# A change to a kernel

A Trainium2 kernel in raw Bass. Each change is traced through the code before it is run; then its result is given, and at the end why.

## The inputs

From the reference program:

~~~python
D_MODEL = 1024
BATCH = 1
SEQ = 128
DEPTH = 2
DEC_BATCH = 1
DEC_SEQ = 256
PAST_LEN = 128
GRID_W = 64
ROPE_BASE = 10000.0
NORM_EPS = 1e-6
N_EVEN = (DEPTH + 1) // 2
N_ODD = DEPTH // 2
D_HALF = D_MODEL // 2
A_HEAD = 64
A_HEADS = D_HALF // A_HEAD
A_DECAY_LORA = 64
A_ICLR_LORA = 64
A_GATE_LORA = 128
GN_EPS = 64e-5
CONV_W = 3
C_HEADS = 8
C_HD = D_MODEL // C_HEADS // 2
Q_BLOCK = 128
P_HEADS = 8
P_NKEYS = 128
P_EXPERTS = P_NKEYS * P_NKEYS
P_QDIM = 256
P_TOPK = 16
P_BLOCK = 128
EVEN_SPLITS = [D_HALF, D_HALF, D_HALF, A_DECAY_LORA, A_ICLR_LORA, A_GATE_LORA, D_HALF, D_HALF, D_HALF]
EVEN_IN = 3 * D_HALF + A_DECAY_LORA + A_ICLR_LORA + A_GATE_LORA + 3 * D_HALF
ODD_IN = 3 * D_MODEL
kernel_name = "hybrid_rwkv7_shortconv_diffattn_peer_dit_step"
~~~

The reference program's inputs, by name, type and shape:

~~~text
x_prompt: float32 [1, 128, 1024]
x_sample: float32 [1, 256, 1024]
c: float32 [1, 1024]
state_rwkv: float32 [1, 1, 2, 8, 64, 64]
cache_k: float32 [1, 1, 128, 8, 2, 64]
cache_v: float32 [1, 1, 128, 8, 128]
c_ctx: float32 [1024]
w_ada: float32 [2, 1024, 6144]
b_ada: float32 [2, 6144]
norm_mix: float32 [2, 1024]
norm_ffn: float32 [2, 1024]
w_in_even: float32 [1, 1024, 3328]
rwkv_w0: float32 [1, 2, 512]
rwkv_w_up: float32 [1, 2, 64, 512]
rwkv_a0: float32 [1, 2, 512]
rwkv_a_up: float32 [1, 2, 64, 512]
rwkv_g_up: float32 [1, 128, 512]
rwkv_k_k: float32 [1, 512]
rwkv_k_a: float32 [1, 512]
rwkv_r_k: float32 [1, 8, 64]
rwkv_ln_g: float32 [1, 512]
rwkv_ln_b: float32 [1, 512]
conv_w: float32 [1, 3, 512]
w_out_even: float32 [1, 1024, 1024]
w_in_odd: float32 [1, 1024, 3072]
diff_lam: float32 [1, 4, 64]
diff_subln: float32 [1, 128]
w_out_odd: float32 [1, 1024, 1024]
peer_w_q: float32 [2, 1024, 2048]
peer_sub_keys: float32 [2, 8, 2, 128, 128]
peer_u: float32 [2, 16384, 1024]
peer_v: float32 [2, 16384, 1024]
final_norm: float32 [1024]
~~~

## The kernel

This version passes the check below. Parts that the changes do not touch are left out, as marked.

~~~python
import math
from contextlib import ExitStack
import concourse.bass as bass
from concourse import mybir
F32 = mybir.dt.float32
F32R = mybir.dt.float32r
U32 = mybir.dt.uint32
BF16 = mybir.dt.bfloat16
ALU = mybir.AluOpType
ACT = mybir.ActivationFunctionType
AX_X = mybir.AxisListType.X
P = 128
D = 1024
DC = D // P
NT = 3
T = NT * P
# ... lines 17 to 19 left out
NF = 4
RING = 4
WB = 4
UNROLL = 8
# ... lines 24 to 28 left out
NORM_EPS = 1e-6
# ... lines 30 to 47 stand in the diff
CONST = {n: i for i, n in enumerate(["ident", "ones", "head_ones", "iota", "rot", "upper", "lower", "upper_eq",
                                     "lower_eq"])}
N_CONST = len(CONST)
def stage_tiles(layer):
    out, at = {}, 0
    for name, of, n in STREAM:
        if of == layer:
# ... lines 55 to 60 stand in the diff
        if name == "peer":
            kinds += ["u"] * NJ + ["v"] * NJ
        else:
            kinds += ["p" if name in ("mix_in", "query") else "d"] * n
# ... lines 65 to 75 left out
LOOK = 18
# ... lines 77 to 79 left out
def bc(ap, axis, n):
    a = ap.unsqueeze(axis)
    shape = list(a.shape)
    shape[axis] = n
    return a.broadcast_to(shape)
def build(nc, A):
    with ExitStack() as ctx:
        def sb(name, shape, dt=F32):
            return ctx.enter_context(nc.sbuf_tensor(name, shape, dt))
        def sb_at(name, shape, base, at, dt=F32R):
            return nc.alloc_sbuf_tensor_at(name, shape, dt, offset=base + 4 * at)
        def sem(name):
            return ctx.enter_context(nc.semaphore(name))
        ps = ctx.enter_context(nc.psum_tensor("ps", [P, 8, 512], F32))
        x = sb("x", [P, NT, D])
        ring = sb("ring", [P, RING, D])
        const = sb("const", [P, N_CONST, P])
        feats = sb("feats", [P, N_FEAT])
        silu_c = sb("silu_c", [P, DC, 2])
# ... lines 99 to 112 left out
        ident, ones, head_ones, iota, rot = (const[:, CONST[n], :] for n in ("ident", "ones", "head_ones", "iota", "rot"))
        def cm(name):
            return const[:, CONST[name], :]
        def ft(name, i=0, n=1):
            return feats[:, FEAT[name] + i:FEAT[name] + i + n]
        def area(at, *dims):
            n = 1
            for d_ in dims:
                n *= d_
            ap = arena[:, at:at + n]
            if len(dims) == 2:
                ap = ap.rearrange("p (a b) -> p a b", a=dims[0])
            elif len(dims) == 3:
                ap = ap.rearrange("p (a b c) -> p a b c", a=dims[0], b=dims[1])
            elif len(dims) == 4:
                ap = ap.rearrange("p (a b c d) -> p a b c d", a=dims[0], b=dims[1], c=dims[2])
            return ap
# ... lines 130 to 134 left out
        KAP, BET, GAM, RHO = range(4)
# ... lines 136 to 141 left out
        rows = area(29440, 3, 512)
# ... lines 143 to 149 stand in the diff
        qs = xn[:, :, :].rearrange("p a b -> p (a b)")[:, 0:1536].rearrange("p (f t) -> p f t", f=NF)
        ql = xn[:, :, :].rearrange("p a b -> p (a b)")[:, 1536:3072].rearrange("p (f t) -> p f t", f=NF)
        lvl = gate_bc[:, :, :].rearrange("p a b -> p (a b)")[:, 0:2 * LEVELS * P].rearrange("p (d l m) -> p d l m", d=2, l=LEVELS)
        half = [stat[:, 12 * d:12 * d + 12] for d in range(2)]
# ... lines 154 to 163 left out
        s0 = xn[:, :, :].rearrange("p a b -> p (a b)")[:, 0:512].rearrange("p (d f v) -> p d f v", d=2, f=NF)
# ... lines 165 to 183 left out
        onehot = [area(1024 * k, 2, 4, P) for k in range(4)]
# ... lines 185 to 187 left out
        pick = area(8192 + LOOK * 64, LOOK * 64).bitcast(BF16).rearrange("p (u m) -> p u m", u=LOOK)
# ... lines 189 to 193 left out
        selT = area(24576, 3, P)
        SM = 24960
# ... lines 196 to 210 left out
        sel3 = area(SM + 1544, 3, 128)
# ... lines 212 to 214 left out
        landed = [sem(f"weight_landed{i}") for i in range(RING)]
        multiplied = sem("multiplied")
        hi_ready = sem("hi_ready")
        lo_ready = {k: sem(f"lo_ready_{k}") for k in "puv"}
        h32_ready = sem("h32_ready")
# ... lines 220 to 225 stand in the diff
        silu_ready = sem("silu_ready")
        mods_ready = sem("mods_ready")
        ada_row_ready = sem("ada_row_ready")
        ada_cols_ready = sem("ada_cols_ready")
# ... lines 230 to 254 left out
        gn_ready = sem("gn_ready")
# ... lines 256 to 290 left out
        selT_taken = sem("selT_taken")
# ... lines 292 to 294 left out
        g_taken = sem("g_taken")
# ... lines 296 to 302 left out
        def mix_y(layer):
            return proj[:, YT_EVEN:YT_EVEN + DC, :] if layer == 0 else yT_odd
# ... lines 305 to 315 stand in the diff
                        return
                    kind, n = TILES[g - RING]
                    sp.wait_ge(multiplied if kind == "d" else lo_ready[kind], (g - RING if kind == "d" else n) + 1)
                    return
                kind, n1 = TILES[g + step - RING]
# ... lines 321 to 324 left out
                sp.wait_ge(multiplied if kind == "d" else lo_ready[kind], it * inc + (value[0] - inc + 1))
            def stream(g0, turns, parts):
                step = len(parts)
                def turn(i):
                    for k, (src, at, inc) in enumerate(parts):
                        g = g0 + k
                        if isinstance(i, int):
                            slot_free(g)
                            tile = src[at]
                        else:
                            slot_free(g, i, step, turns)
                            tile = src[bass.ds(i * inc + at, 1)].rearrange("a p n -> (a p) n")
                        sp.dma_start(ring[:, g % RING, :], tile).then_inc(landed[g % RING], 16)
                turn(0)
                if turns > 1:
                    with sp.Fori(1, turns) as i:
                        turn(i)
            def load_all(src, g0, n):
                turns = n // RING
                first = 0
                for m in range(1, turns):
                    if TILES[g0 + m * RING - RING][0] == TILES[g0 + m * RING - 1][0]:
                        first = m
                        break
                for m in range(first):
                    stream(g0 + m * RING, 1, [(src, m * RING + k, 0) for k in range(RING)])
                stream(g0 + first * RING, turns - first, [(src, first * RING + k, RING) for k in range(RING)])
                for k in range(turns * RING, n):
                    stream(g0 + k, 1, [(src, k, 0)])
# ... lines 354 to 364 stand in the diff
                    load_all(A["mix_v1"], at["mix_in"] + 16, 8)
                load_all(A[f"mix_out{layer}"], at["mix_out"], 8)
                load_all(A[f"query{layer}"], at["query"], 16)
                g0 = at["peer"]
                u, v = A[f"u{layer}"], A[f"v{layer}"]
# ... lines 370 to 376 left out
                load_all(v[RING:NJ], g0 + NJ + RING, NJ - RING)
        @block.tensor
        def _(pe):
            def tile_landed(g0, k, it=0):
# ... lines 381 to 407 stand in the diff
                inc = sum(x == kind for x, _ in TILES[g:g + step]) if step else 0
                pe.wait_ge(lo_ready[kind], (n + 1) + it * inc)
                return w_hi[:, g % WB, :], w_lo[:, g % WB, :]
            def by_hT(out, w):
                hi, lo = (x.rearrange("p (c n) -> p c n", c=DC) for x in w)
                for c in range(DC):
                    pe.matmul(out, hi[:, c, :], hT_hi[:, c, :], start=(c == 0), stop=False)
                    pe.matmul(out, hi[:, c, :], hT_lo[:, c, :], start=False, stop=False)
                    mm = pe.matmul(out, lo[:, c, :], hT_hi[:, c, :], start=False, stop=(c == DC - 1))
# ... lines 417 to 423 stand in the diff
                        for c in range(4):
                            mm = pe.transpose(ps[:, 2 * t + hf, c * P:(c + 1) * P],
                                              xn[:, t, (4 * hf + c) * P:(4 * hf + c + 1) * P], ident)
# ... lines 427 to 429 left out
            def project(g0, count, base, rotated=0):
                for n in range(count):
# ... lines 432 to 434 left out
                    by_hT(ps[:, n % 4, 0:T], w).then_inc(multiplied, 1)
# ... lines 436 to 444 left out
            def row_project_hT(g0):
                for nb in range(2):
                    for q in range(4):
                        hi, lo = (y.rearrange("p (c n) -> p c n", c=2) for y in split_landed(g0, nb * 4 + q))
# ... lines 449 to 455 left out
                        mm.then_inc(multiplied, 1)
            def row_project(g0, act):
                for nb in range(2):
                    for q in range(4):
                        g = g0 + nb * 4 + q
                        pe.wait_ge(landed[g % RING], 16 * (g // RING + 1))
# ... lines 462 to 467 left out
                        mm.then_inc(multiplied, 1)
# ... lines 469 to 475 left out
            def rwkv_prep():
# ... lines 477 to 491 left out
                for f in range(NF):
# ... lines 493 to 500 stand in the diff
                n = [0]
                def open_bank(need=None):
                    w = max(n[0] - 5, 0 if need is None else need + 1)
                    if w > 0:
                        pe.wait_ge(fill_taken, w)
# ... lines 506 to 513 stand in the diff
                        b = open_bank()
                        for f in range(NF):
                            mm = pe.transpose(ps[:, b, f * P:(f + 1) * P], src[:, f, ts], ident)
# ... lines 517 to 519 left out
                    for l_, r_ in ((BET, KAP), (KAP, BET), (GAM, KAP), (BET, RHO), (GAM, RHO)):
                        for hf in range(2):
                            b = open_bank()
                            for h4 in range(4):
                                f, kp = head(h4, hf)
# ... lines 525 to 530 stand in the diff
                        p_at = n[0]
# ... lines 532 to 560 left out
                    for hf in range(2):
                        b = open_bank(last_x[1] if hf == 0 else None)
                        for h4 in range(4):
# ... lines 564 to 566 left out
                            if t > 0:
                                pe.matmul(o, dv[kp, KAP, f, ts], zst[d][kp, f, :], start=True, stop=False)
# ... lines 569 to 579 stand in the diff
                        o = ps[kp, b, f * P:(f + 1) * P]
                        hs = slice(h * HD, (h + 1) * HD)
                        if t > 0:
                            pe.matmul(o, zst[d][kp, f, :], dv[kp, RHO, f, ts], start=True, stop=False)
# ... lines 584 to 589 stand in the diff
                            f, kp = head(h // 2, h % 2)
# ... lines 591 to 595 left out
            def group_norm():
                pe.wait_ge(gn_in, 1)
                for f in range(NF):
                    pe.matmul(ps[:, f, 0:T], head_ones, oT[:, f, :], start=True, stop=True).then_inc(gn_ready, 1)
                pe.wait_ge(gn_in, 2)
# ... lines 601 to 607 stand in the diff
                for hf in range(2):
                    for c in range(4):
                        mm = pe.transpose(ps[:, 6 + hf, c * P:(c + 1) * P], qk[:, 8 + 4 * hf + c, 0:P], ident)
# ... lines 611 to 663 left out
            def peer(layer):
# ... lines 665 to 678 left out
                def u_tile(k):
# ... lines 680 to 682 left out
                    by_hT(ps[:, 6 + k % 2, 0:T], w).then_inc(multiplied, 1)
                def chosen_T(t):
# ... lines 685 to 699 stand in the diff
                    for t in range(NT):
# ... lines 701 to 707 left out
                pe.wait_ge(g_taken, 96 * (layer + 1))
                pe.wait_ge(selT_taken, NT * (layer + 1))
                def v_tile(g, n, it=0, step=0, first=False, last=False):
                    hi, lo = split_landed(g, 0, it, UNROLL if step else 0)
# ... lines 712 to 718 left out
                    mm.then_inc(multiplied, 1)
# ... lines 720 to 729 left out
            for layer in range(2):
                at = stage_tiles(layer)
# ... lines 732 to 738 stand in the diff
                    pe.wait_ge(proj_taken, 26)
# ... lines 740 to 756 left out
        def _(act):
            order = [0]
            def chained(ins):
                order[0] += 1
                ins.then_inc(act_order, 1)
                act.wait_ge(act_order, order[0])
            def high(g, it=0, step=0):
                act.wait_ge(landed[g % RING], 16 * (g // RING + 1) + it * (16 * step // RING))
# ... lines 765 to 776 stand in the diff
                        act.wait_ge(x_in, 32)
# ... lines 778 to 781 left out
                    act.activation(norm_std[:, col:col + 1], norm_ss[:, col:col + 1], ACT.Sqrt, scale=1.0 / D,
# ... lines 783 to 789 stand in the diff
                    act.wait_ge(xT_ready, 6 * n + 2 * t + 1)
# ... lines 791 to 796 left out
                    act.activation(hT_hi[:, 0:4, t * P:(t + 1) * P], hT32[:, 0:4, t * P:(t + 1) * P], ACT.Copy).then_inc(hT_by_act, 1)
            def take_projection(g0, count, dst, total):
                for n in range(WB):
                    high(g0 + n)
                for n in range(count):
                    act.wait_ge(multiplied, g0 + n + 1)
                    if n + WB < total:
                        high(g0 + n + WB)
                    act.activation(dst[:, n, :], ps[:, n % 4, 0:T], ACT.Copy).then_inc(proj_taken, 1)
            def rwkv_prep():
# ... lines 807 to 809 left out
                for m in range(20):
# ... lines 811 to 814 left out
                    if m < 16:
                        act.activation([lam, aa][wa][d][:, f, :], ps[:, m % 4, 0:T], ACT.Sigmoid,
                                       bias=ft(["w0", "a0"][wa], 4 * d + f)).then_inc(lora_taken, 1)
                    else:
                        act.activation(gT[:, f, :], ps[:, m % 4, 0:T], ACT.Copy).then_inc(lora_taken, 1)
                for f in range(NF):
# ... lines 821 to 839 stand in the diff
                        high(stage_tiles(1)["mix_in"] + m)
                    act.wait_ge(multiplied, stage_tiles(1)["mix_in"] + 16 + 4 * (n // 3) + 4)
                    act.activation(vrow[:, n % 3, 512 * (n // 3):512 * (n // 3) + 512], ps[:, n, :], ACT.Copy).then_inc(v_taken, 1)
                for hf in range(2):
                    act.wait_ge(krow_ps, hf + 1)
                    act.activation(krow[:, hf * 512:(hf + 1) * 512], ps[:, 6 + hf, :], ACT.Copy).then_inc(krow_ready, 1)
# ... lines 846 to 857 left out
                for n in range(24):
# ... lines 859 to 862 left out
                    act.activation(pT[:, n % 2, 0:nb, :], ps[:, 4 + n % 2, 0:nb * P].rearrange("p (a b) -> p a b", a=nb),
                                   ACT.Copy).then_inc(pT_taken, 1)
# ... lines 865 to 867 left out
                act.activation(oss, oss, ACT.Sqrt, scale=1.0 / P, bias=ft("eps", 0)).then_inc(on_root, 1)
# ... lines 869 to 874 left out
            def peer(layer):
                at = stage_tiles(layer)["peer"]
                for t in range(NT):
                    for b in range(4):
                        act.wait_ge(scores_ready, 12 * layer + 4 * t + b + 1)
                        act.activation(sc[t][:, 4 * b:4 * b + 4, :], ps[:, b, :].rearrange("p (a b) -> p a b", a=4),
                                       ACT.Copy).then_inc(scores_taken, 1)
# ... lines 882 to 888 left out
                def take_group(t, n):
                    b, q, k = (n // 4) % 2, n % 4, n % 4
                    done = 4 * NT * layer + 4 * t + n // 8
                    if q == 0 and done:
# ... lines 893 to 899 stand in the diff
                for k in range(NJ):
# ... lines 901 to 905 left out
                    act.wait_ge(multiplied, at + k + 1)
# ... lines 907 to 922 left out
                def high_in(j, r):
                    g = g0 + j
                    act.wait_ge(landed[g % RING], 16 * (g // RING + 1) + r * (16 * 2 * GJ // RING))
                    act.wait_ge(multiplied, (g - WB + 1) + r * 2 * GJ)
                    act.activation(w_hi[:, g % WB, :], ring[:, g % RING, :], ACT.Copy).then_inc(hi_ready, 1)
                for i in range(ASLOTS):
                    act.wait_ge(act_stored[i], 16 * (NJ * (layer + 1) // ASLOTS))
                with act.Fori(0, NJ // (2 * GJ) - 1) as r:
                    for b in range(2):
                        for k in range(GJ):
                            high_in(WB + GJ * b + k, r)
                        act.wait_ge(ga_f32, (NJ * layer + GJ * (b + 1)) + r * 2 * GJ)
# ... lines 935 to 947 stand in the diff
                    rwkv_prep()
                    group_norm()
                else:
                    take_projection(at["mix_in"], 16, qk, 24)
# ... lines 952 to 958 left out
        def _(dve):
            order = [0]
            def chained(ins):
                order[0] += 1
                ins.then_inc(dve_order, 1)
# ... lines 964 to 979 stand in the diff
                for t in range(NT):
# ... lines 981 to 989 left out
# ... lines 990 to 996 stand in the diff
                    dve.wait_ge(xT_ready, 6 * n + 2 * t + 2)
                    for c in range(4):
                        ins = dve.tensor_scalar(hT32[:, 4 + c, t * P:(t + 1) * P], ps[:, 2 * t + 1, c * P:(c + 1) * P],
                                                mod_scale[:, layer, w, 4 + c, COND[t]:COND[t] + 1],
                                                mods[:, layer, 24 * w + 4 + c, COND[t]:COND[t] + 1], ALU.mult, ALU.add)
# ... lines 1002 to 1019 left out
            def residual(n, bank, ready):
                dve.wait_ge(gate_taken, 4 * (n + 1))
                for nb in range(2):
                    dve.wait_ge(multiplied, ready[nb])
                    for t in range(NT):
# ... lines 1025 to 1029 left out
                        tt(x[:, t, cols], x[:, t, cols], tmp, ALU.add).then_inc(x_updated, 1)
# ... lines 1031 to 1039 left out
                    ins = dve.tensor_scalar(y[:, f, :], z[:, f, :], ft("conv", 4 + f), None, ALU.mult)
# ... lines 1041 to 1046 left out
                            ins = dve.scalar_tensor_tensor(out, src, ft("conv", w + f), out, ALU.mult, ALU.add)
                    chained(ins)
                tt(proj[:, BG:BG + NF, :], proj[:, BG:BG + NF, :], y, ALU.mult).then_inc(conv_done, 1)
            def rwkv_prep():
# ... lines 1051 to 1060 left out
                for d in range(2):
# ... lines 1062 to 1071 left out
                    dve.tensor_copy(nil, half[d][:, 0:1]).then_inc(q_ready, 1)
# ... lines 1073 to 1085 left out
                    chained(tt(dv[:, KAP], dv[:, KAP], kk, ALU.mult))
                chained(tt(qs, kdsum, proj[:, R_:R_ + NF, :], ALU.mult))
# ... lines 1088 to 1093 stand in the diff
                dve.wait_ge(lora_taken, 20)
                ins.then_inc(prep_done, 1)
            def rwkv_units():
# ... lines 1097 to 1101 left out
                    return ps[:, b, :]
# ... lines 1103 to 1108 stand in the diff
                        dve.tensor_copy(rows[:, w, :], filled()).then_inc(fill_taken, 1)
                    for hf in range(2):
                        b = four(filled())
                        chained(tt(mat[:, hf, ATM], b, bc(cm(strict_T), 1, 4), ALU.mult))
                        chained(tt(mat[:, hf, XTM], mat[:, hf, ATM], bc(lvl[:, 1 - d, 0, :], 1, 4), ALU.mult))
                        tt(mat[:, hf, XTM], bc(ident, 1, 4), mat[:, hf, XTM], ALU.subtract).then_inc(fill_taken, 1)
                    for hf in range(2):
                        b = four(filled())
                        chained(tt(mat[:, hf, XM], b, bc(lvl[:, d, 0, :], 1, 4), ALU.mult))
                        tt(mat[:, hf, XM], bc(ident, 1, 4), mat[:, hf, XM], ALU.subtract).then_inc(fill_taken, 1)
                    for which, mask in ((AKM, strict_T), (RBM, incl), (RGM, incl)):
                        for hf in range(2):
                            tt(mat[:, hf, which], four(filled()), bc(cm(mask), 1, 4), ALU.mult).then_inc(fill_taken, 1)
                    for lv in range(1, LEVELS):
                        for hf in range(2):
                            tt(mat[:, hf, PM], four(filled()), bc(lvl[:, d, lv, :], 1, 4), ALU.mult).then_inc(fill_taken, 1)
# ... lines 1125 to 1138 left out
                    else:
                        tt(ot, ot, y, ALU.add).then_inc(fill_taken, 1)
                    if q < 4:
                        s = filled()[:, 0:NF * HD].rearrange("p (f v) -> p f v", f=NF)
                        g = dec[d].rearrange("p (f t) -> p f t", t=NT)
                        if q < 2:
                            dve.tensor_tensor(zst[d], s, bc(g[:, :, t], 2, HD), ALU.mult).then_inc(fill_taken, 1)
# ... lines 1146 to 1149 left out
                            tt(zst[d], s0[:, d], bc(g[:, :, t1], 2, HD), ALU.mult).then_inc(state_ready, 1)
# ... lines 1151 to 1192 left out
                chained(dve.tensor_scalar(lamc[:, 3:4], ft("subln"), 1.0 - LAM_INIT, None, ALU.mult))
# ... lines 1194 to 1229 left out
            def rank(layer, t, lows):
                s = sc[t]
                for r in range(2):
                    lo = slice(8 * r, 8 * r + 8)
# ... lines 1234 to 1259 left out
                for r in range(2):
                    lo = slice(8 * r, 8 * r + 8)
# ... lines 1262 to 1273 left out
                tt(tv, tv, bc(gsum[:, 1, :], 2, TOPK), ALU.subtract).then_inc(gexp_in, 1)
# ... lines 1275 to 1283 left out
                for w, n in ((0, LOOK), (1, TOPK)):
                    lows(1)
                    m = eq[:, 0:n, :]
# ... lines 1287 to 1300 stand in the diff
                    k, g = n % 4, 96 * layer + GROUPS * t + n
                    if g >= 4:
                        dve.wait_ge(g_ready, g - 3)
                    tt(onehot[k][:, 0], bc(iota, 1, 4), bc(selT[:, 0, 4 * n:4 * n + 4], 2, P), ALU.is_equal)
# ... lines 1305 to 1311 left out
            def peer(layer):
# ... lines 1313 to 1331 left out
                def gated(j, r):
# ... lines 1333 to 1342 left out
                    dve.wait_ge(multiplied, (g - 1) + r * 2 * GJ)
# ... lines 1344 to 1346 left out
                    tt(ga_lo[:, k % 2, :], ga[:, k % 2, :], ga_hi[:, k % 2, :].bitcast(F32), ALU.subtract).then_inc(ga_ready, 1)
# ... lines 1348 to 1354 stand in the diff
                at = stage_tiles(layer)
                normalise(2 * layer)
                if layer == 0:
                    modulation(0)
# ... lines 1359 to 1363 left out
                if layer == 0:
                    short_conv()
# ... lines 1366 to 1372 stand in the diff
                mo = at["mix_out"]
# ... lines 1374 to 1381 left out
                residual(2 * layer + 1, lambda nb, t: 2 * t + nb, (end, end))
# ... lines 1383 to 1388 stand in the diff
            pool.dma_start(scan_mask, A["scan_mask"]).then_inc(lora_in, 16)
            pool.wait_ge(prep_done, 1)
            pool.dma_start(s0, A["state"]).then_inc(state_in, 16)
            for d in range(2):
                pool.wait_ge(state_ready, d + 1)
                pool.dma_start(A["out_state"][d], sfin[:, d]).then_inc(outs_done, 16)
            pool.wait_ge(hT_by_dve, 2 * NT)
            pool.dma_start(skT, A["keys"][0]).then_inc(keys_in, 16)
            pool.wait_ge(x_updated, 12)
            pool.dma_start(ckT, A["cache_kT"]).then_inc(caches_in, 16)
            pool.dma_start(cv, A["cache_v"]).then_inc(caches_in, 16)
            pool.dma_start(ropec, A["rope"]).then_inc(caches_in, 16)
            pool.dma_start(lamv, A["diff_lam"].partition_broadcast(P)).then_inc(caches_in, 16)
            pool.wait_ge(krow_ready, 2)
            pool.dma_start(A["out_k"], krow).then_inc(outs_done, 16)
            pool.wait_ge(v_taken, 6)
            pool.dma_start(A["out_v"], vrow[:, 0, :]).then_inc(outs_done, 16)
            pool.wait_ge(outs_done, 64)
            pool.wait_ge(hT_by_dve, 4 * NT)
            pool.dma_start(skT, A["keys"][1]).then_inc(keys_in, 16)
            pool.wait_ge(x_updated, 19)
            pool.dma_start(fin_g, A["final_norm"].partition_broadcast(P)).then_inc(fin_in, 16)
            pool.wait_ge(xn_ready, NT * 4 + 1)
            pool.dma_start(A["y_prompt"], xn[:, 0, :]).then_inc(outs_done, 16)
            pool.wait_ge(xn_ready, NT * 4 + 3)
            pool.dma_start(A["y_sample"].rearrange("(t p) d -> p t d", p=P), xn[:, 1:3, :]).then_inc(outs_done, 16)
            pool.wait_ge(outs_done, 96)
def kernel(**inputs):
# ... lines 1417 to 1429 left out
    cond = np.stack([z["c_ctx"], z["c"][0]])
    b_ada = z["b_ada"].reshape(2, 48, P).transpose(2, 0, 1).reshape(P, 96)
# ... lines 1432 to 1438 stand in the diff
    eye = np.eye(P, dtype=np.float32)
    rot = np.zeros((P, P), np.float32)
# ... lines 1441 to 1446 left out
    consts = {"ident": eye, "ones": np.ones((P, P), np.float32),
              "head_ones": (a[:, None] // HD == a[None, :] // HD).astype(np.float32),
              "iota": np.tile(a.astype(np.float32), (P, 1)), "rot": rot, "upper": up, "lower": up.T,
# ... lines 1450 to 1477 left out
    for layer in range(2):
# ... lines 1479 to 1488 left out
    A = {}
    for k, v in arr.items():
        A[k] = nc.dram_tensor(f"in_{k}", v.shape, mybir.dt.from_np(v.dtype), kind="ExternalInput").ap()
    outs = {"y_prompt": (P, D), "y_sample": (2 * P, D), "out_state": (2, P, NF, HD), "out_k": (P, D), "out_v": (P, D)}
    for k, shape in outs.items():
        A[k] = nc.dram_tensor(k, shape, F32, kind="ExternalOutput").ap()
# ... lines 1495 to 1500 left out
~~~

## The check

Each version is built for the chip and then run in the instruction-level simulator with its race detector on. The run must end, and the outputs must be finite and agree with the reference within bounds. A version can fail by a data race, a semaphore race, a deadlock, NaN or inf, wrong values, a read of memory that it has not written, or a refusal by the build. The simulator fills memory that was never written with NaN and refuses most reads of bytes that still belong to an earlier tile.

## Change 1, to the kernel above

~~~diff
--- before.py
+++ after.py
@@ -30,18 +30,20 @@
 GN_EPS = 64e-5
 LAM_INIT = 0.8 - 0.6 * math.exp(-0.3)
 N_MIX_IN = [26, 24]
-STREAM = [("ada", 0, 48), ("mix_in", 0, N_MIX_IN[0]), ("ada", 1, 48), ("mix_out", 0, 8), ("query", 0, 16),
+STREAM = [("ada_mix", 0, 16), ("mix_in", 0, N_MIX_IN[0]), ("ada_rest", 0, 32), ("ada", 1, 48), ("mix_out", 0, 8), ("query", 0, 16),
           ("peer", 0, 2 * NJ), ("mix_in", 1, N_MIX_IN[1]), ("mix_out", 1, 8), ("query", 1, 16), ("peer", 1, 2 * NJ)]
 ADA_BLOCKS = 12
-ADA1_EARLY = 9
+ADA_PREP = 12
+ADA_UNITS = 21
+ADA_END = 24
+UNIT_TILES = [8, 8, 8, 4, 4, 4]
 LEVELS = 7
-N_PARAM_LOADS = 3
 UNITS = [(0, 0), (1, 0), (0, 1), (1, 2), (0, 2), (1, 1)]
 N_FILLS = len(UNITS) * (3 + 10 + 6 * (LEVELS - 2) + 4 + 4) + 4
 FEAT = {}
 _at = 0
 for _name, _n in [("w0", 8), ("a0", 8), ("k_k", 4), ("k_a", 4), ("r_k", 4), ("ln_g", 4), ("ln_b", 4),
-                  ("conv", 12), ("norm_mix", 16), ("norm_ffn", 16), ("b_ada", 96), ("cond", 16), ("subln", 1), ("eps", 2)]:
+                  ("conv", 12), ("norm_mix", 16), ("norm_ffn", 16), ("b_ada", 96), ("cond", 16), ("subln", 1), ("eps", 2), ("fold", 2)]:
     FEAT[_name] = _at
     _at += _n
 N_FEAT = _at
@@ -55,6 +57,14 @@
             out[name] = at
         at += n
     return out
+def ada_tile_at(s, k):
+    layer, q = divmod(s, ADA_BLOCKS)
+    at = stage_tiles(layer)
+    if layer:
+        return at["ada"] + 4 * q + k
+    return at["ada_mix"] + 4 * q + k if q < 4 else at["ada_rest"] + 4 * (q - 4) + k
+def ada_bank(s):
+    return 6 if ADA_PREP <= s < ADA_UNITS else s % 3
 def tile_kinds():
     kinds = []
     for name, layer, n in STREAM:
@@ -143,7 +153,7 @@
         rhs_s = area(29440 + 1536, 512)
         sa_s = area(29440 + 2048, 512)
         zst = [hTf[:, 2560 + d * 256:2816 + d * 256].rearrange("p (f v) -> p f v", f=NF) for d in range(2)]
-        ada_row = area(31488, 2, 512)[0:2]
+        ada_row = area(32000, 2, 512)
         ada_cols = ps[:, 7, 416:512].rearrange("p (n k) -> p n k", k=2)
         oT = proj[:, K_:K_ + NF, :]
         gT = proj[:, CG:CG + NF, :]
@@ -220,6 +230,8 @@
         ga_f32 = sem("ga_f32")
         ga_high = sem("ga_high")
         params_in = sem("params_in")
+        feats_in = sem("feats_in")
+        levels_in = sem("levels_in")
         x_in = sem("x_in")
         state_in = sem("state_in")
         cond_sig = sem("cond_sig")
@@ -305,11 +317,7 @@
         block = ctx.enter_context(nc.Block())
         @block.sync
         def _(sp):
-            sp.dma_start(feats[:, :], A["feats"]).then_inc(params_in, 16)
-            sp.dma_start(const[:, :, :], A["const"]).then_inc(params_in, 16)
-            sp.dma_start(x[:, 0, :], A["x_prompt"]).then_inc(x_in, 16)
-            sp.dma_start(x[:, 1:3, :], A["x_sample"].rearrange("(t p) d -> p t d", p=P)).then_inc(x_in, 16)
-            sp.dma_start(lvl, A["levels"]).then_inc(params_in, 16)
+            sp.dma_start(feats[:, :], A["feats"]).then_inc(feats_in, 16)
             def slot_free(g, it=None, step=0, turns=0):
                 if it is None:
                     if g < RING:
@@ -354,11 +362,17 @@
             def store_act(layer, k):
                 sp.wait_ge(gelu_done, NJ * layer + k + 1)
                 sp.dma_start(act_dram[k], act_out[:, k % ASLOTS, :]).then_inc(act_stored[k % ASLOTS], 16)
-            load_all(A["ada0"], stage_tiles(0)["ada"], 48)
+            load_all(A["ada0"][0:RING], 0, RING)
+            sp.dma_start(x[:, 0, :], A["x_prompt"]).then_inc(x_in, 16)
+            sp.dma_start(x[:, 1:3, :], A["x_sample"].rearrange("(t p) d -> p t d", p=P)).then_inc(x_in, 16)
+            sp.dma_start(const[:, :, :], A["const"]).then_inc(params_in, 16)
+            for k in range(RING, 16):
+                stream(k, 1, [(A["ada0"], k, 0)])
             for layer in range(2):
                 at = stage_tiles(layer)
                 if layer == 0:
                     load_all(A["mix_in0"], at["mix_in"], 26)
+                    load_all(A["ada0"][16:48], at["ada_rest"], 32)
                     load_all(A["ada1"], stage_tiles(1)["ada"], 48)
                 else:
                     load_all(A["mix_in1"], at["mix_in"], 16)
@@ -381,27 +395,32 @@
                 g = g0 + k
                 pe.wait_ge(landed[g % RING], 16 * (g // RING + 1) + it * 16)
                 return ring[:, g % RING, :].rearrange("p (c n) -> p c n", c=DC)
-            def ada(layer, q0, q1):
-                if layer == 0:
-                    pe.wait_ge(silu_ready, 1)
-                def to_columns(q):
-                    pe.wait_ge(ada_row_ready, ADA_BLOCKS * layer + q + 1)
-                    for c in range(4):
-                        mm = pe.transpose(ada_cols[:, 4 * q + c, :], ada_row[:, q % 2, c * P:(c + 1) * P], ident[0:2, 0:2])
-                    mm.then_inc(ada_cols_ready, 1)
-                for q in range(q0, q1):
-                    if q >= q0 + 3:
-                        pe.wait_ge(ada_row_ready, ADA_BLOCKS * layer + q - 2)
+            def ada_tile(s, k):
+                if k == 0:
+                    done = s if ada_bank(s) == 6 else s - 2
+                    if done > 0:
+                        pe.wait_ge(ada_row_ready, done)
+                w = tile_landed(ada_tile_at(s, k), 0).rearrange("p c n -> p (c n)")
+                for cc in range(2):
+                    c = 2 * k + cc
+                    g = 32 * (c % 4)
+                    mm = pe.matmul(ps[g:g + 2, ada_bank(s), :], silu_c[:, c, :], w[:, 512 * cc:512 * cc + 512],
+                                   start=(c < 4), stop=(c >= 4))
+                mm.then_inc(multiplied, 1)
+                if k == 1 and s not in (0, 4, ADA_PREP):
+                    ada_columns(s - 1)
+            def ada_columns(s):
+                pe.wait_ge(ada_row_ready, s + 1)
+                if s >= ADA_BLOCKS:
+                    pe.wait_ge(mods_ready, 2)
+                for c in range(4):
+                    mm = pe.matmul(ada_cols[:, 4 * (s % ADA_BLOCKS) + c, :], ada_row[:, s % 2, c * P:(c + 1) * P], ft("fold", 0, 2),
+                                   start=True, stop=True)
+                mm.then_inc(ada_cols_ready, 1)
+            def ada(s0, s1):
+                for s in range(s0, s1):
                     for k in range(4):
-                        w = tile_landed(stage_tiles(layer)["ada"], 4 * q + k).rearrange("p c n -> p (c n)")
-                        for cc in range(2):
-                            c = 2 * k + cc
-                            mm = pe.matmul(ps[0:2, q % 3, :], silu_c[:, c, :], w[:, 512 * cc:512 * cc + 512],
-                                           start=(c == 0), stop=(c == DC - 1))
-                        mm.then_inc(multiplied, 1)
-                    if q > q0:
-                        to_columns(q - 1)
-                to_columns(q1 - 1)
+                        ada_tile(s, k)
             def split_landed(g0, k, it=0, step=0):
                 g = g0 + k
                 kind, n = TILES[g]
@@ -417,7 +436,7 @@
                 return mm
             def norm_T(n):
                 if n == 0:
-                    pe.wait_ge(params_in, 16 * N_PARAM_LOADS)
+                    pe.wait_ge(params_in, 16)
                 for t in range(NT):
                     pe.wait_ge(xn_ready, NT * n + t + 1)
                     for hf in range(2):
@@ -493,8 +512,10 @@
                     pe.matmul(ps[:, 4 + f, 0:T], head_ones, qs[:, f, :], start=True, stop=True).then_inc(knorm_ready, 1)
                 pe.wait_ge(lora_taken, 20)
                 pe.wait_ge(knorm_root, NF)
-                ada(1, 0, ADA1_EARLY)
+                ada(4, ADA_PREP)
+                ada_columns(ADA_PREP - 1)
                 pe.wait_ge(rkd_ready, 1)
+                pe.wait_ge(mods_ready, 2)
                 for f in range(NF):
                     pe.matmul(ps[:, 4 + f, 0:T], head_ones, qs[:, f, :], start=True, stop=True).then_inc(bonus_ready, 1)
             def rwkv_units():
@@ -506,8 +527,14 @@
                     b = n[0] % 6
                     n[0] += 1
                     return b
+                tiles = [4 * ADA_PREP, 0]
+                def ada_between():
+                    if tiles[0] < tiles[1]:
+                        ada_tile(tiles[0] // 4, tiles[0] % 4)
+                        tiles[0] += 1
                 pe.wait_ge(prep_done, 1)
                 for q, (d, t) in enumerate(UNITS):
+                    tiles[1] = tiles[0] + UNIT_TILES[q]
                     ts = slice(t * P, (t + 1) * P)
                     dv = dirv[d]
                     for src in (dv[:, BET], dv[:, GAM], proj[:, V_:V_ + NF]):
@@ -525,6 +552,8 @@
                                 mm = pe.matmul(ps[:, b, h4 * P:(h4 + 1) * P], dv[kp, l_, f, ts], dv[kp, r_, f, ts],
                                                start=True, stop=True)
                             mm.then_inc(fill_ready, 1)
+                        if UNIT_TILES[q] > 4 or l_ == KAP:
+                            ada_between()
                     base = n[0]
                     last_x = [base - 10 + 2, base - 10 + 3]
                     for lv in range(1, LEVELS):
@@ -569,11 +598,13 @@
                             mm = pe.matmul(o, mat[:, hf, AKM, h4, :], rows[:, 2, h * HD:(h + 1) * HD],
                                            start=(t == 0), stop=True)
                         mm.then_inc(fill_ready, 1)
+                    ada_between()
                     b = open_bank(n[0] - 1)
                     for h in range(NH):
                         mm = pe.matmul(ps[:, b, h * HD:(h + 1) * HD], mat[:, h % 2, XTM, h // 2, :],
                                        rhs_s[:, h * HD:(h + 1) * HD], start=True, stop=True)
                     mm.then_inc(fill_ready, 1)
+                    ada_between()
                     b = open_bank(n[0] - 1)
                     for h in range(NH):
                         f, kp = head(h // 2, h % 2)
@@ -584,6 +615,8 @@
                         pe.matmul(o, rows[:, 2, hs], mat[:, h % 2, RGM, h // 2, :], start=(t == 0), stop=False)
                         mm = pe.matmul(o, sa_s[:, hs], mat[:, h % 2, RBM, h // 2, :], start=False, stop=True)
                     mm.then_inc(fill_ready, 1)
+                    while tiles[0] < tiles[1]:
+                        ada_between()
                     if q < 4:
                         b = open_bank()
                         for h in range(NH):
@@ -601,7 +634,8 @@
                 for f in range(NF):
                     pe.matmul(ps[:, 4 + f, 0:T], head_ones, kk[:, f, :], start=True, stop=True).then_inc(gn_ready, 1)
                 pe.wait_ge(gn_root, NF)
-                ada(1, ADA1_EARLY, ADA_BLOCKS)
+                ada(ADA_UNITS, ADA_END)
+                ada_columns(ADA_END - 1)
             def attention():
                 pe.wait_ge(v_taken, 6)
                 pe.wait_ge(rot_taken, 16)
@@ -685,15 +719,15 @@
                     pe.wait_ge(sel_ready, NT * layer + t + 1)
                     pe.wait_ge(scores_taken, 12 * (layer + 1))
                     for w in range(3):
-                        mm = pe.transpose(ps[:, 4, w * P:(w + 1) * P], sel3[:, w, :], ident)
+                        mm = pe.transpose(ps[:, 5, w * P:(w + 1) * P], sel3[:, w, :], ident)
                     mm.then_inc(selT_ready, 1)
                 def gate_group(n):
                     k = n % 4
                     pe.wait_ge(onehot_ready, n + 1)
-                    if n >= 2:
-                        pe.wait_ge(g_taken, n - 1)
+                    if n >= 4:
+                        pe.wait_ge(g_taken, n - 3)
                     for q in range(4):
-                        mm = pe.matmul(ps[:, k % 2, q * P:(q + 1) * P], onehot[k][:, 0, q, :], onehot[k][:, 1, q, :],
+                        mm = pe.matmul(ps[:, k, q * P:(q + 1) * P], onehot[k][:, 0, q, :], onehot[k][:, 1, q, :],
                                        start=True, stop=True)
                     mm.then_inc(g_ready, 1)
                 for k in range(NJ):
@@ -732,7 +766,9 @@
                 if layer:
                     pe.wait_ge(x_updated, 12)
                 if layer == 0:
-                    ada(0, 0, ADA_BLOCKS)
+                    pe.wait_ge(silu_ready, 1)
+                    ada(0, 4)
+                    ada_columns(3)
                 norm_T(2 * layer)
                 if layer == 0:
                     project(at["mix_in"], 26, 0)
@@ -765,12 +801,12 @@
                 if SPLITS_BEFORE[g] >= WB:
                     act.wait_ge(multiplied, (g - WB + 1) + it * step)
                 act.activation(w_hi[:, g % WB, :], ring[:, g % RING, :], ACT.Copy).then_inc(hi_ready, 1)
-            def ada_rows(layer, q0, q1):
-                for q in range(q0, q1):
-                    act.wait_ge(multiplied, stage_tiles(layer)["ada"] + 4 * q + 4)
-                    if ADA_BLOCKS * layer + q >= 2:
-                        act.wait_ge(ada_cols_ready, ADA_BLOCKS * layer + q - 1)
-                    act.activation(ada_row[:, q % 2, :], ps[0:2, q % 3, :], ACT.Copy).then_inc(ada_row_ready, 1)
+            def ada_rows(s0, s1):
+                for s in range(s0, s1):
+                    act.wait_ge(multiplied, ada_tile_at(s, 3) + 1)
+                    if s >= 2:
+                        act.wait_ge(ada_cols_ready, s - 1)
+                    act.activation(ada_row[:, s % 2, :], ps[:, ada_bank(s), :], ACT.Copy).then_inc(ada_row_ready, 1)
             def norm_stats(n):
                 for t in range(NT):
                     if n == 0:
@@ -783,7 +819,7 @@
                                    bias=ft("eps", 0)).then_inc(std_ready, 1)
             def norm_evac(n):
                 w, layer = n % 2, n // 2
-                act.wait_ge(mods_ready, layer + 1)
+                act.wait_ge(mods_ready, min(n + 1, 3))
                 if n == 1:
                     act.wait_ge(outs_done, 32)
                 for t in range(NT):
@@ -821,19 +857,19 @@
                     act.wait_ge(knorm_ready, f + 1)
                     act.activation(ql[:, f, :], ps[:, 4 + f, 0:T], ACT.Sqrt).then_inc(knorm_root, 1)
                 for d in range(2):
-                    ada_rows(1, [0, 2][d], [2, 5][d])
+                    ada_rows([4, 6][d], [6, 9][d])
                     act.wait_ge(q_ready, d + 1)
                     dv = dirv[d]
                     for dst, src, sg in (((RHO, qs, -1.0), (KAP, ql, -1.0), (GAM, qs, 1.0)) if d == 0 else
                                          ((RHO, ql, 1.0), (KAP, qs, 1.0), (GAM, ql, -1.0))):
                         act.activation(dv[:, dst], src, ACT.Exp, scale=sg).then_inc(exp_ready, 1)
                     act.activation(dec[d], half[d], ACT.Exp, scale=-1.0).then_inc(exp_ready, 1)
-                ada_rows(1, 5, ADA1_EARLY)
+                ada_rows(9, ADA_UNITS)
             def group_norm():
                 for f in range(NF):
                     act.wait_ge(gn_ready, NF + f + 1)
                     act.activation(qs[:, f, :], ps[:, 4 + f, 0:T], ACT.Sqrt, scale=1.0 / HD, bias=ft("eps", 1)).then_inc(gn_root, 1)
-                ada_rows(1, ADA1_EARLY, ADA_BLOCKS)
+                ada_rows(ADA_UNITS, ADA_END)
             def attention():
                 for n in range(6):
                     for m in ([20, 21, 22, 23] if n == 0 else []):
@@ -893,7 +929,7 @@
                         act.wait_ge(g_stored[b], 16 * done)
                     act.wait_ge(g_ready, 96 * layer + GROUPS * t + n + 1)
                     act.activation(gstage[:, b, :, 4 * q:4 * q + 4].rearrange("p j t -> p t j"),
-                                   ps[:, k % 2, :].rearrange("p (t j) -> p t j", t=4), ACT.Copy).then_inc(g_taken, 1)
+                                   ps[:, k, :].rearrange("p (t j) -> p t j", t=4), ACT.Copy).then_inc(g_taken, 1)
                     if q == 3:
                         act.wait_ge(g_taken, 96 * layer + GROUPS * t + n + 1)
                         store_block(b, 8 * t + n // 4)
@@ -935,13 +971,13 @@
                         load_tiles(r * 2 + (b + 2), b)
                 for j in range(NJ - 2 * GJ + WB, NJ):
                     high(g0 + j)
-            act.wait_ge(params_in, 16 * N_PARAM_LOADS)
+            act.wait_ge(feats_in, 16)
             act.activation(silu_c[:, :, :], ft("cond", 0, 16).rearrange("p (c k) -> p c k", k=2), ACT.Sigmoid).then_inc(cond_sig, 1)
             for layer in range(2):
                 at = stage_tiles(layer)
                 norm_stats(2 * layer)
                 if layer == 0:
-                    ada_rows(0, 0, ADA_BLOCKS)
+                    ada_rows(0, 4)
                 norm_evac(2 * layer)
                 if layer == 0:
                     take_projection(at["mix_in"], 26, proj, 26)
@@ -964,16 +1000,16 @@
                 dve.wait_ge(dve_order, order[0])
             def tt(out, a, b, op):
                 return dve.tensor_tensor(out, a, b, op)
-            def modulation(layer):
-                dve.wait_ge(ada_cols_ready, ADA_BLOCKS * (layer + 1))
-                ba = ft("b_ada", 48 * layer, 48)
+            def modulation(part):
+                layer, lo, hi = [(0, 0, 16), (0, 16, 48), (1, 0, 48)][part]
+                dve.wait_ge(ada_cols_ready, [4, 12, 24][part])
                 m = mods[:, layer]
-                chained(tt(m, ada_cols, bc(ba, 2, 2), ALU.add))
-                for w in range(2):
+                chained(tt(m[:, lo:hi, :], ada_cols[:, lo:hi, :], bc(ft("b_ada", 48 * layer + lo, hi - lo), 2, 2), ALU.add))
+                for w in [[0], [1], [0, 1]][part]:
                     nw = ft("norm_mix" if w == 0 else "norm_ffn", 8 * layer, 8)
                     ins = dve.scalar_tensor_tensor(mod_scale[:, layer, w], m[:, 24 * w + 8:24 * w + 16, :], 1.0, bc(nw, 2, 2),
                                                    ALU.add, ALU.mult)
-                    if w == 0:
+                    if part == 2 and w == 0:
                         chained(ins)
                 ins.then_inc(mods_ready, 1)
             def normalise(n):
@@ -990,7 +1026,7 @@
                     ins.then_inc(xn_ready, 1)
             def norm_evac(n):
                 w, layer = n % 2, n // 2
-                dve.wait_ge(mods_ready, layer + 1)
+                dve.wait_ge(mods_ready, min(n + 1, 3))
                 if n == 1:
                     dve.wait_ge(outs_done, 32)
                 for t in range(NT):
@@ -1088,6 +1124,7 @@
                 for f in range(NF):
                     ins = dve.tensor_scalar(qs[:, f, :], qs[:, f, :], ft("r_k", f), None, ALU.mult)
                 ins.then_inc(rkd_ready, 1)
+                modulation(1)
                 for f in range(NF):
                     dve.wait_ge(bonus_ready, f + 1)
                     ins = tt(proj[:, R_ + f, :], ps[:, 4 + f, 0:T], proj[:, V_ + f, :], ALU.mult)
@@ -1103,6 +1140,7 @@
                 def four(ap):
                     return ap.rearrange("p (h m) -> p h m", h=4)
                 dve.wait_ge(prep_done, 1)
+                dve.wait_ge(levels_in, 16)
                 for q, (d, t) in enumerate(UNITS):
                     strict_T, strict, incl = [("upper", "lower", "upper_eq"), ("lower", "upper", "lower_eq")][d]
                     for w in range(3):
@@ -1287,14 +1325,18 @@
                     chained(tt(m, bc(at_uv[w].rearrange("p k h -> p (k h)"), 1, n), iota_u[:, 0:n, :], ALU.is_equal))
                     chained(tt(pick[:, 0:n, :].rearrange("p u (k h) -> p u k h", h=NH), m.rearrange("p u (k h) -> p u k h", h=NH),
                                bc(table[w], 2, TOPK), ALU.mult))
-                    chained(dve.tensor_reduce(sel3[:, w, :], pick[:, 0:n, :].rearrange("p u m -> p m u"), AX_X, ALU.add))
+                    while n > 2:
+                        half = n // 2
+                        chained(tt(pick[:, 0:half, :], pick[:, 0:half, :], pick[:, n - half:n, :], ALU.add))
+                        n -= half
+                    chained(tt(sel3[:, w, :], pick[:, 0, :], pick[:, 1, :], ALU.add))
                 dve.wait_ge(gexp_ready, NT * layer + t + 1)
                 chained(dve.tensor_reduce(gsum[:, 0, :], tv, AX_X, ALU.add))
                 chained(dve.reciprocal(gsum[:, 0, :], gsum[:, 0, :]))
                 tt(sel3[:, 2, :].rearrange("p (k h) -> p h k", h=NH), tv, bc(gsum[:, 0, :], 2, TOPK), ALU.mult).then_inc(sel_ready, 1)
                 lows(None)
                 dve.wait_ge(selT_ready, NT * layer + t + 1)
-                dve.tensor_copy(selT, ps[:, 4, 0:3 * P].rearrange("p (w t) -> p w t", w=3)).then_inc(selT_taken, 1)
+                dve.tensor_copy(selT, ps[:, 5, 0:3 * P].rearrange("p (w t) -> p w t", w=3)).then_inc(selT_taken, 1)
                 dve.wait_ge(selT_taken, NT * layer + t + 1)
             def spread(layer, t, lows):
                 for n in range(GROUPS):
@@ -1348,7 +1390,8 @@
                 with dve.Fori(0, NJ // (2 * GJ)) as r:
                     for j in range(2 * GJ):
                         gated(j, r)
-            dve.wait_ge(params_in, 16 * N_PARAM_LOADS)
+            chained(dve.memset(ps[:, 0:7, :], 0.0))
+            dve.wait_ge(feats_in, 16)
             dve.wait_ge(cond_sig, 1)
             tt(silu_c[:, :, :], silu_c[:, :, :], ft("cond", 0, 16).rearrange("p (c k) -> p c k", k=2), ALU.mult).then_inc(silu_ready, 1)
             for layer in range(2):
@@ -1366,7 +1409,7 @@
                     rwkv_prep()
                     rwkv_units()
                     group_norm()
-                    modulation(1)
+                    modulation(2)
                 else:
                     attention()
                 gate_rows(2 * layer)
@@ -1383,6 +1426,8 @@
             normalise(4)
         @block.gpsimd
         def _(pool):
+            pool.wait_ge(multiplied, stage_tiles(0)["mix_in"] + 8)
+            pool.dma_start(lvl, A["levels"]).then_inc(levels_in, 16)
             pool.wait_ge(multiplied, stage_tiles(0)["mix_in"] + 26)
             pool.dma_start(lora, A["lora"]).then_inc(lora_in, 16)
             pool.dma_start(gup, A["gup"]).then_inc(lora_in, 16)
@@ -1432,7 +1477,8 @@
     feats = [cols(z["rwkv_w0"]), cols(z["rwkv_a0"]), cols(z["rwkv_k_k"]), cols(z["rwkv_k_a"]), cols(z["rwkv_r_k"]),
              cols(z["rwkv_ln_g"]), cols(z["rwkv_ln_b"]), cols(z["conv_w"]), cols(z["norm_mix"]), cols(z["norm_ffn"]),
              b_ada, cond.reshape(2, DC, P).transpose(2, 1, 0).reshape(P, 16), cols(z["diff_subln"]),
-             np.tile(np.array([[NORM_EPS, GN_EPS]], np.float32), (P, 1))]
+             np.tile(np.array([[NORM_EPS, GN_EPS]], np.float32), (P, 1)),
+             (np.arange(P)[:, None] % 32 == np.arange(2)[None, :]).astype(np.float32)]
     arr["feats"] = np.concatenate(feats, axis=1)
     a = np.arange(P)
     up = (a[None, :] > a[:, None]).astype(np.float32)
~~~

### Trace

**Step 1. Inventory, hunk by hunk.**
- STREAM splits layer-0 ada into tiles 0..15, then mix_in 16..41, ada_rest 42..73 and ada1 74..121. New constants give unit tiles summing to 36. FEAT gains "fold".
- `ada_tile_at` and `ada_bank` are new: bank 6 for s 12..20, otherwise s%3.
- `ada_row` moves from 31488 on two partitions to 32000 on 128.
- New semaphores are feats_in and levels_in; params_in now counts const alone.
- SP reorders its loads.
- PE: `ada_tile` and `ada_columns` use four row quadrants, then a fold matmul into bank 7 columns 416..511. norm_T waits params_in 16. Prep, units and group_norm call the ada pieces.
- Peer: selT goes to bank 5, gate groups use banks 0..3.
- ACT: `ada_rows` reads all partitions; `mods_ready` becomes min(n+1, 3).
- DVE: three-part modulation, a levels_in wait, a fold tree over pick, and a memset of banks 0..6.
- Pool loads lvl. The host appends fold.

**Step 2. Is the stacked matmul right?** For c=0..3, `g = 32 * (c % 4)` writes partitions g..g+1 with start true. c=4..7 return to the same quadrants with start false. The Trainium skill's PSUM page scopes a first matmul's bit clear to bank × written quadrants, so quadrant 32 does not clear quadrant 0. Each quadrant sums two products. Output starts 0/32/64/96 are legal column tiles. `fold` is 1 where p%32 equals the column, so the [128,128] by [128,2] product sums four partials per condition.

**Step 3. Can the unwritten partitions give NaN?** ACT reads `ps[:, ada_bank(s), :]`, including partitions 2..31. `chained(dve.memset(ps[:, 0:7, :], 0.0))` completes before silu_ready, and PE waits silu_ready before s=0. Later leftovers are finite and meet zeros in fold. Bank 6 columns 384..511 hold the memset. This closes.

**Step 4. Parameters.** ACT waits feats_in before reading cond and eps; DVE does so too. Const is first used by PE in norm_T after params_in 16. DVE's mask and ident reads in units come long after its xT_ready waits, which follow PE's wait. lvl is loaded by Pool, and DVE waits levels_in 16 before the units. `ada_row` ends at 33024 floats; the arena's size is in left-out lines, so nothing can be said there.

**Step 5. First sections.** s=0..3 use banks 0,1,2,0. At s=3, done=1, so row 0 has been taken. Columns 0,1,2 are issued at k==1 of s=1,2,3, and `ada_columns(3)` follows. DVE's modulation(0) waits 4 and handles columns 0..15, giving mods_ready 1. norm_evac(0) waits 1. These counts agree.

**Step 6. Prep.** s=4..11 run after lora_taken 20 and knorm_root 4, so banks 0..3 and ACT's bank 7 read are finished. ACT takes 4,5, then 6..8, then 9..20. q_ready comes from DVE work that does not await these rows in printed lines. DVE signals rkd_ready and waits for ada_cols_ready 12, which PE reaches through `ada_columns(ADA_PREP - 1)`. PE waits mods_ready 2 before bonus matmuls touch bank 7, so DVE's bank 7 read is over. No cycle appears.

**Step 7. Units.** Tile counts: q=0..2 take 8 each, q=3..5 take 4, which is sections 12..20. For s=12, done=12. For s=13, done=13 means row 12 has left bank 6. `ada_columns(12)` at s=13, k=1 waits ada_row_ready 13 and mods_ready 2. ACT's row 14 waits ada_cols_ready 13, supplied by that call. Fill banks stay `n[0] % 6`, clear of 6 and 7. In the last unit one tile follows the KAP pair, one follows rhs, one follows sa, and the `while` issues tile (20,3) after the output fill. Its k==1 tile issued columns(19), not columns(20).

**Step 8. Who waits for row 20 before bank 6 is reused?** ACT's last trip of `ada_rows(9, ADA_UNITS)` reads `ps[:, 6, :]` after multiplied reaches 74+36=110, then makes ada_row_ready 21. PE's next work is group_norm: gn_in 1, banks 0..3, gn_in 2, then `pe.matmul(ps[:, 4 + f, 0:T], ...)`. With f=2 this writes bank 6. The first PE wait on value 21 is inside `ada_columns(20)`, reached from tile (21,1), after that write.

**Step 9. Does gn_in 2 carry the order indirectly?** gn_in is raised to release matmuls over oT and then kk; DVE's group_norm body is left out. ACT's printed group_norm begins with `act.wait_ge(gn_ready, NF + f + 1)`, so it signals nothing between row 20 and the second matmul group. The only signal after the row 20 read and before that group is ada_row_ready 21 itself, and DVE's printed modulation waits only ada_cols. DVE's state work uses Pool and PE. ACT's program order puts its own Sqrt after row 20, yet gn_root is awaited only after all four matmuls have been issued. Thus ACT's read and PE's write of bank 6, on all quadrants, have no printed edge. The old code ended its early batch with `to_columns(q1 - 1)`, whose ada_row_ready wait covered the last row; the prep call keeps that form, but the unit batch has none.

**Step 10. Group_norm tail.** s=21..23 use banks 0,1,2 with done 19,20,21, after gn_root 4. Bank 7 column writes follow ACT's bank 7 read. modulation(2) waits 24. These counts fit.

**Step 11. Peer changes.** The tree for n=18: half 9 leaves 9; half 4 adds 5..8 and leaves 5; half 2 adds 3..4 and leaves 3; half 1 adds slot 2 and leaves 2; the last add makes sel3. For 16 it halves to 2. One nonzero term per sum keeps bf16 exact, and each step is chained. Gate group n=4 waits g_taken 1, freeing bank 0. selT in bank 5 is clear of banks 0..3 and 6..7; v tiles wait selT_taken and g_taken.

**Step 12. Weighing.** The arithmetic, counts and masks hold up. The standing fault is the missing order between ACT's copy of section 20 from bank 6 and the second group_norm matmul set at f=2. In time the copy is likely to end first, so values would be right, but a race detector looks for an ordering edge. An unseen DVE wait could supply one, though no printed line suggests it. The forecast is a data race on PSUM bank 6.

Verdict before the run: it fails with a data race (chance of passing: 27 in 100).

### Result

The version failed with a data race.

~~~text
PsumBankConflict: PSUM bank conflict (core 0): PE WRITE(ps) and the earlier Activation READ(ps) both use PSUM bank 6, partitions 0-31, and nothing orders them: the earlier instruction is Activation instruction #129 and engine PE is only synchronized with Activation instructions through #128.
Prior Instruction I-15977 : ACT Activation wait:S[ada_cols_ready]>=19 out=[dt.float32@arena_set+32000:[[33024, 128], [1, 512]]] in=[dt.float32@ps_set+3072:[[4096, 128], [1, 512]], 0, 1, 0] func=ActivationFunctionType.Copy  update:S[ada_row_ready]++1
Current Instruction I-4616 :  PE Matmult out=[dt.float32@ps_set+3072:[[4096, 128], [1, 384]]] in=[dt.float32@arena_set+29184:[[33024, 128], [1, 384]], dt.float32@const_set+256:[[1152, 128], [1, 128]]] start_tensor_calc=True stop_tensor_calc=True tile_size=(128, 128) tile_position=(0, 0)  update:S[gn_ready]++1
~~~

## Trying a fix

Steps 8 and 9 found it: Activation #129, waiting `ada_cols_ready` >= 19, is the row 20 copy; offset 3072 is bank 6, and PE's 384-column matmul is f=2. PE needs `ada_row_ready` 21 (`ADA_UNITS`) before that second loop. No other printed section lacks its wait.

~~~diff
--- before.py
+++ after.py
@@ -632,4 +632,5 @@
                     pe.matmul(ps[:, f, 0:T], head_ones, oT[:, f, :], start=True, stop=True).then_inc(gn_ready, 1)
                 pe.wait_ge(gn_in, 2)
+                pe.wait_ge(ada_row_ready, ADA_UNITS)
                 for f in range(NF):
                     pe.matmul(ps[:, 4 + f, 0:T], head_ones, kk[:, f, :], start=True, stop=True).then_inc(gn_ready, 1)
~~~

Row 20's copy raises `ada_row_ready` to 21, so bank 6 is read before f=2 writes it. No deadlock: that copy needs multiplied 110 and `ada_cols_ready` 19, both supplied by PE during the units. Row 21 cannot raise the count early, since its tiles follow this wait. The remaining risk is a later fault in code that the stopped run never reached, chiefly the peer changes, whose printed counts agree. Chance of passing: 80 in 100.

The patched version passed the check.

The run confirms that the wait on 21 orders the two accesses to bank 6 and that the simulated kernel ends with values within bounds; the patched version was not run on a chip. It cures the fault and keeps the whole change. The wait stands before the loop, so f=0 and f=1, which write banks 4 and 5, also wait, and their possible overlap with the copy is given up. The printed lines show no other place to mend.

## Why change 1 failed

The rule is that no two engines may touch one PSUM bank in the same partitions unless something orders them. It stands in the message and on the Trainium skill's PSUM page. By that page, an overlap on a chip raises a collision error and mostly gives the reader wrong data. An early PE write would also replace columns 0..383 of section 20's 512. Neither was run.

The kernel before the change had the same `4 + f` matmuls. They were safe because its ada sections used banks `q % 3`, which these matmuls do not touch. The wait in `to_columns(q1 - 1)` for the early batch's last row would have been enough by itself.

The trace in hindsight. Steps 8 and 9 decided it, and both hold. Recounted: 16+26+32 = 74, 74+36 = 110, done values 19, 20, 21, and the 18, 9, 5, 3, 2 fold. Step 9 rested partly on DVE's left-out group_norm body; the message settles that no edge comes from there. Step 4 left the arena's size open; the printed row stride 33024 equals the end of `ada_row`, so it fits. Step 12's view that the copy would end first is a guess about timing. The peer changes of step 11, which the stopped run may not have reached, pass in the patched version as part of the whole.

To carry over. When a batch of producer and evacuation steps is split across phases or moved to another PSUM bank, check that the next phase's first write to that bank is ordered, by a wait or a chain of waits, after the last evacuation of the batch, not only after the one before it.
